# A change to a kernel

A Trainium2 kernel in raw Bass. Each change is traced through the code before it is run; then its result is given, and at the end why.

## The inputs

From the reference program:

~~~python
D_MODEL = 1024
BATCH = 1
SEQ = 256
DEPTH = 2
N_MIXERS = 2
N_HEADS = 8
HEAD_DIM = D_MODEL // N_HEADS
DIFF_HALF = HEAD_DIM // 2
MOBA_BLOCK = 256
MOBA_TOPK = 3
Q_BLOCK = 128
D_FF = -(-8 * D_MODEL // (3 * 256)) * 256
N_BUCKETS = 32
MAX_EXACT = N_BUCKETS // 2
MAX_DISTANCE = 2048
N_MOBA_LAYERS = (DEPTH + 1) // 2
N_DIFF_LAYERS = DEPTH // 2
RMS_EPS = 1e-6
NEG_INF = -1e30
DEPTH_2 = 1
D_MIX = D_MODEL
D_POOL = D_MIX // 2
D_LRU = D_MIX - D_POOL
POOL_WINDOWS = (2, 4, 8, 16)
N_POOL_GROUPS = len(POOL_WINDOWS)
POOL_GROUP_WIDTH = D_POOL // N_POOL_GROUPS
LRU_HEADS = 8
LRU_BLOCK = D_LRU // LRU_HEADS
CONV_WIDTH = 4
LRU_C = 8.0
D_FF_2 = 4 * D_MODEL
PLE_DIM = 256
D_IN_PROJ = D_POOL + D_LRU + D_LRU
_drawn_inputs = setup_inputs
def setup_inputs(seed=0):
    out = dict(first_inputs(seed))
    for name, value in second_inputs(seed + 1).items():
        if name != "x":
            out[name + "_2"] = value
    return out
def setup_inputs(seed=0):
    import zlib
    import numpy as np
    out = dict(_drawn_inputs(seed))
    spreads = {}
    factors = {'pool_b_2': 8.0,
     'pool_scale_2': 3.873,
     'conv_b_2': 8.0,
     'gate_a_b_2': 64.0,
     'gate_x_b_2': 64.0,
     'norm_ple_g_2': 36.693,
     'b_ple_gate_2': 200.0}
    for name, (base, spread) in spreads.items():
        noise = np.random.default_rng([zlib.crc32(name.encode()), seed]).standard_normal(out[name].shape)
        drawn = base * np.exp(spread * noise) if base else spread * noise
        out[name] = __import__('jax').numpy.asarray(drawn.astype(out[name].dtype))
    for name, factor in factors.items():
        out[name] = (out[name] * factor).astype(out[name].dtype)
    return out
~~~

## The kernel

This version passes the check below. Parts that the changes do not touch are left out, as marked.

~~~python
import math
from contextlib import ExitStack
import numpy as np
import concourse.bass as bass
from concourse import mybir
F32 = mybir.dt.float32
F32R = mybir.dt.float32r
BF16 = mybir.dt.bfloat16
ACT = mybir.ActivationFunctionType
ALU = mybir.AluOpType
AX_X = mybir.AxisListType.X
P = 128
D = 1024
KT = D // P
S = 256
ST = S // P
DEPTH = 2
HEADS = 8
HD = D // HEADS
HALF = HD // 2
D_FF = -(-8 * D // (3 * 256)) * 256
# ... lines 22 to 33 left out
LRU_BLOCK = 64
D_FF_2 = 4 * D
PLE = 256
RING = 3
SLAB = 2048
PAIRS = HEADS // 2
FF_CHUNKS = D_FF // 256
UP_CHUNKS = D_FF_2 // 256
PER_LAYER = 3 * PAIRS + KT // 2 + 3 * FF_CHUNKS
ATTN = [l * PER_LAYER for l in range(DEPTH)]
OPROJ = [a + 3 * PAIRS for a in ATTN]
FFN = [o + KT // 2 for o in OPROJ]
# ... lines 46 to 51 left out
SH_A, SC_A, G_A, SH_F, SC_F, G_F = range(6)
ADA_RING = 3
FLIP_BANKS = [4, 5, 6, 7, 3, 2]
MISC = 3
FF_ACC = [4, 5, 6, 7]
OP_ACC = [0, 1, 2, 7]
ROW_C = 6 * DEPTH * KT
R_NORM, R_MIX, R_MLP, R_PLE, R_FINAL, R_PLE_B, R_CONV_W, R_CONV_B, R_GA_B = 0, 64, 72, 80, 88, 96, 104, 120, 124
# ... lines 60 to 63 left out
class Slab:
    def __init__(self, first, stride=0, i=0):
        self.first, self.stride, self.i = first, stride, i
    def __add__(self, k):
        return Slab(self.first + k, self.stride, self.i)
    @property
    def place(self):
        return self.first % RING
    @property
    def turn(self):
        return self.first // RING + (self.stride // RING) * self.i if self.stride else self.first // RING
    def plus(self, k):
        return self.first + k + self.stride * self.i if self.stride else self.first + k
# ... lines 77 to 92 left out
def build(nc, x, c, rel_bias, ada_w, ada_b, norm_g, moba_w_qkv, moba_w_o, diff_w_qkv, diff_w_o, diff_lambda,
# ... lines 94 to 96 left out
    V, A, T, G = nc.vector, nc.scalar, nc.tensor, nc.gpsimd
    ds = bass.ds
    LINE = 3 * P
    line_dram = nc.dram_tensor("bias_line", (HEADS, LINE), F32, kind="Internal").ap()
    with ExitStack() as ctx:
        def sb(name, shape, dt=F32):
            return ctx.enter_context(nc.sbuf_tensor(name, shape, dt))
        def sem(name):
            return ctx.enter_context(nc.semaphore(name))
        raw = sb("raw", [P, RING, SLAB])
        w_hi = sb("w_hi", [P, RING, SLAB], F32R)
        w_lo = sb("w_lo", [P, RING, SLAB], F32R)
        ada_raw = sb("ada_raw", [P, ADA_RING, 2, D])
        ada_sum = sb("ada_sum", [P, 3, D])
        xt = sb("xt", [P, KT, S])
        y = sb("y", [P, KT, S])
        sq = sb("sq", [P, 2, 2, S])
        h_hi = sb("h_hi", [P, KT, S], F32R)
        h_lo = sb("h_lo", [P, KT, S], F32R)
        o_hi = sb("o_hi", [P, KT, S], F32R)
        o_lo = sb("o_lo", [P, KT, S], F32R)
        silu_g = sb("silu_g", [P, 2, S])
        hid = sb("hid", [P, 2, S])
        hid_hi = sb("hid_hi", [P, 2, S], F32R)
        hid_lo = sb("hid_lo", [P, 2, S], F32R)
        qkv = sb("qkv", [P, 3, 2, S])
        bias = sb("bias", [P, HEADS, LINE])
# ... lines 124 to 130 left out
        ones = sb("ones", [P, P])
# ... lines 132 to 135 left out
        gain = sb("gain", [P, 4 * DEPTH, KT])
        rms = sb("rms", [P, S])
        rstd = sb("rstd", [P, S])
# ... lines 139 to 141 left out
        eps = sb("eps", [P, 1])
# ... lines 143 to 159 left out
        xb, gate_r, gate_i, a_t, th, mult = (view(n) for n in range(6))
        bias_flat = bias[:].rearrange("p a b -> p (a b)")
# ... lines 162 to 171 left out
        out_tok = ada_raw[:, 0]
        x_tok = y[:].rearrange("p a b -> p (a b)").rearrange("p (t d) -> p t d", t=ST)
        ps = ctx.enter_context(nc.psum_tensor("ps", [P, 8, 512], F32))
        def acc(banks, t):
# ... lines 176 to 181 stand in the diff
        c_pair_ready = sem("c_pair_ready")
        rows_loaded, small_loaded, x_loaded = sem("rows_loaded"), sem("small_loaded"), sem("x_loaded")
        rowsA_loaded = sem("rowsA_loaded")
        ident_step, const_ready, diag_zero = sem("ident_step"), sem("const_ready"), sem("diag_zero")
        tab_turned, tab_ready, c_ready = sem("tab_turned"), sem("tab_ready"), sem("c_ready")
        rel_turned, rel_ready, line_zero, line_ready, line_stored, bias_loaded = (
            sem(n) for n in ("rel_turned", "rel_ready", "line_zero", "line_ready", "line_stored", "bias_loaded"))
        x_turned, x_ready = sem("x_turned"), sem("x_ready")
# ... lines 190 to 196 stand in the diff
        pt_done, pt_act, pt_dve, pv_done, o_hi_ready, o_ready = (
            sem(n) for n in ("pt_done", "pt_act", "pt_dve", "pv_done", "o_hi_ready", "o_ready"))
        head_copied, head_sq, head_sum, head_rms, head_rstd, head_norm = (
            sem(n) for n in ("head_copied", "head_sq", "head_sum", "head_rms", "head_rstd", "head_norm"))
# ... lines 201 to 212 left out
        p_turned, p_hi_ready, p_lo_ready = (sem(n) for n in ("p_turned", "p_hi_ready", "p_lo_ready"))
        proj_done, proj_out, gate_out, gate_mixed = (
            sem(n) for n in ("proj_done", "proj_out", "gate_out", "gate_mixed"))
        final_ready, final_turned, final_out, stored = (
            sem(n) for n in ("final_ready", "final_turned", "final_out", "stored"))
# ... lines 218 to 223 stand in the diff
            return w.rearrange("(j k p) n -> p j k n", p=P, k=2)[:, ds(j, 1)].rearrange("p j k n -> p (j k) n")
# ... lines 225 to 232 left out
        def _(sp):
# ... lines 234 to 246 stand in the diff
                (rowsB, R_PLE, KT, row_tiles(norm_ple_g_2[0])), (rowsB, R_FINAL, KT, row_tiles(norm_final_g_2)),
# ... lines 248 to 254 left out
            )
# ... lines 256 to 262 stand in the diff
                with sp.Fori(1, PAIRS) as j:
                    for t in range(3):
                        load(Slab(ATTN[l] + t, 3, j), cols(w_qkv[l], j * 256 + t * D), False)
# ... lines 266 to 281 left out
            for g, w in enumerate((gate_a_w_2, gate_x_w_2)):
                for hh in range(2):
                    at = slice(hh * LRU_BLOCK, (hh + 1) * LRU_BLOCK)
# ... lines 285 to 302 left out
            for t in range(ST):
                sp.wait_ge(out_act, t + 1)
                sp.wait_ge(out_dve, t + 1)
                sp.dma_start(out[0, t * P:(t + 1) * P, :], out_tok[:, t]).then_inc(stored, 16)
            sp.wait_ge(stored, 16 * ST)
# ... lines 308 to 318 stand in the diff
                            pattern=[[-1, P]], channel_multiplier=1).then_inc(ident_step, 1)
            G.memset(flip[:], 0.0).then_inc(ident_step, 1)
            pool.wait_ge(ident_step, 3)
# ... lines 322 to 329 stand in the diff
                last = G.tensor_copy(line[:, a:b], rel_t[:, k:k + 1].to_broadcast([HEADS, b - a]))
# ... lines 331 to 334 left out
            for first, at, width in ((0, 0, S), (P, S, P)):
                src = bass.AP(line_dram.tensor, first, [[1, P], [LINE, HEADS], [1, width]])
# ... lines 337 to 353 left out
        def _(pe):
# ... lines 355 to 358 left out
            def col_slab(n, h_base=None):
                pe.wait_ge(slab_lo, n.plus(1))
                wh, wl = as_cols(w_hi[:, n.place]), as_cols(w_lo[:, n.place])
                for k in range(KT):
                    if h_base is not None:
                        pe.wait_ge(h_ready, h_base + k + 1)
                    for o in range(2):
                        cs = slice(o * P, o * P + P)
# ... lines 367 to 378 left out
            def row_slab(n, banks, hi, lo, first, final):
                pe.wait_ge(slab_lo, n.plus(1))
                wh, wl = as_rows(w_hi[:, n.place]), as_rows(w_lo[:, n.place])
                for t in range(KT):
                    cs = slice(t * P, t * P + P)
# ... lines 384 to 389 left out
            def sum_squares(norm):
                for b in range(KT // 2):
                    pe.wait_ge(sq_ready, 4 * norm + b + 1)
                    for o in range(2):
# ... lines 394 to 401 stand in the diff
                last.then_inc(ada_reduced, 1)
            def clear_acc(banks):
                for b in banks:
                    T.matmul(ps[:, b], zeros[:, 0:P], zeros[:], start=True, stop=True, skip_group_check=True)
# ... lines 406 to 421 left out
            T.transpose(ps[:, 2, 0:P], rowsB, ident[:]).then_inc(tab_turned, 1)
            pe.wait_ge(tab_ready, 1)
            T.transpose(ps[:, 0, 0:R_SUBLN + 1], rowsC[0:R_SUBLN + 1, :], ident[0:R_SUBLN + 1, 0:R_SUBLN + 1])\
# ... lines 425 to 440 stand in the diff
                    pe.wait_ge(p_ready, pairs)
                    for hh in range(2):
                        u, b = hh * units, 5 + hh
# ... lines 444 to 446 left out
                def attend(pairs):
                    pe.wait_ge(qkv_out, pairs * 3)
                    v = qkv[:, 2]
                    for hh in range(2):
                        pe.wait_ge((pt_act, pt_dve)[hh], pairs)
                        hs = slice(hh * HD, hh * HD + HD)
                        T.matmul(ps[:, MISC, hh * S:(hh + 1) * S], v[:, 0, hs], pt[:, hh, 0:S],
                                 start=True, stop=False, skip_group_check=True)
# ... lines 455 to 463 stand in the diff
                    q, k = qkv[:, 0], qkv[:, 1]
                    for hh in range(2):
                        for cc in range(units):
                            if l == 0:
                                rs = slice(0, P)
                                late, early = ps[:, 4, hh * S:(hh + 1) * S], ps[:, 5, hh * P:(hh + 1) * P]
# ... lines 470 to 476 stand in the diff
                def pair(j, n, first):
                    pairs = j + PAIRS * l
                    col_slab(n, 8 * 2 * l if first else None)
                    col_slab(n + 1)
                    if not first:
                        turn_probs(pairs)
# ... lines 483 to 498 stand in the diff
                        attend(pairs)
                        if l == 0:
                            pe.wait_ge(ada_acc, 2 * 20)
                            reduce_mods(5, 3)
# ... lines 503 to 517 stand in the diff
                col_slab(Slab(FFN[l]), 8 * (2 * l + 1))
                col_slab(Slab(FFN[l] + 1))
                if l == 0:
                    pe.wait_ge(ada_acc, 2 * 24)
                    reduce_mods(MISC, 1)
                with pe.Fori(0, (FF_CHUNKS - 1) // 2) as i:
                    for c2 in range(2):
# ... lines 525 to 528 left out
                        if l == 0 and c2 == 1:
                            pe.wait_ge(ada_acc, i * 8 + 2 * 28)
                            pe.wait_ge(mod_ready, i + 6)
                            reduce_mods(MISC, 1)
                        down(n + 2, i * 2 + (FF_CHUNKS * l + c2 + 1), False)
                down(Slab(FFN[l] + 3 * FF_CHUNKS - 1), FF_CHUNKS * (l + 1), True)
                sum_squares(3 + 4 * l)
                sum_squares(4 + 4 * l)
            hb = 8 * 4
            for s in range(4):
                if s == 3:
                    pe.wait_ge(mix_out, 1)
# ... lines 541 to 547 stand in the diff
                                    xb[:, t], start=True, stop=True)
# ... lines 549 to 601 left out
        def _(act):
            def split_hi(n):
# ... lines 604 to 608 left out
                A.activation(w_hi[:, n.place], raw[:, n.place], ACT.Copy).then_inc(slab_hi, 1)
            def norm(k, src, wait):
                A.preload_act_table(ACT.Sqrt)
                for b in range(KT // 2):
# ... lines 613 to 626 stand in the diff
                    if shift is None:
                        A.activation(h_hi[:, t], y[:, t], ACT.Copy).then_inc(h_hi_ready, 1)
# ... lines 629 to 631 left out
            act.wait_ge(tab_ready, 1)
            A.activation(c_act[:], tabA[:, ROW_C:ROW_C + KT], ACT.Silu).then_inc(c_ready, 1)
            for b in range(4):
                act.wait_ge(x_turned, b + 1)
# ... lines 636 to 647 stand in the diff
                    act.wait_ge(s_negmax, pairs)
                    for u in range(2 * units):
                        A.activation(prob[:, u, 0:S], prob[:, u, 0:S], ACT.Exp, bias=maxes[:, 0, u:u + 1],
                                     accum_out=sums[:, 0, u:u + 1])
                        last = A.activation(prob[:, u, S:S + P], prob[:, u, S:S + P], ACT.Exp,
                                            bias=maxes[:, 1, u:u + 1], accum_out=sums[:, 1, u:u + 1])
                    last.then_inc(s_exp, 1)
# ... lines 655 to 657 left out
                def heads_out(pairs, at):
                    act.wait_ge(pv_done, pairs)
                    if l == 0:
                        A.activation(o_hi[:, at], ps[:, MISC], ACT.Copy).then_inc(o_hi_ready, 1)
# ... lines 662 to 708 stand in the diff
                    act.wait_ge(slab_done, n.plus(1))
                    A.activation(silu_g[:], ps[:, n.place], ACT.Silu).then_inc(silu_ready, 1)
# ... lines 711 to 719 left out
                with act.Fori(0, (FF_CHUNKS - 1) // 2) as i:
                    for c2 in range(2):
# ... lines 722 to 725 left out
                        split_hi(n + 4)
# ... lines 727 to 733 stand in the diff
                    act.wait_ge(lam_step, 2)
                    A.activation(lam_s[:, 2:4], lam_s[:, 0:2], ACT.Exp).then_inc(lam_exp, 1)
                    act.wait_ge(lruc_step, 2)
                    A.activation(lruc[:, 2], lruc[:, 1], ACT.Exp).then_inc(lruc_exp, 1)
# ... lines 738 to 813 left out
            for j in range(4):
# ... lines 815 to 817 left out
                for o in range(2):
                    t = 2 * j + o
                    last = A.activation(gate[:, o], ps[:, (PLE_GATE + j) % RING, o * S:(o + 1) * S], ACT.Sigmoid,
                                        bias=tabB[:, R_PLE_B + t:R_PLE_B + t + 1])
# ... lines 822 to 828 left out
        def _(dve):
            def split_lo(n):
                if n.first >= N_SLABS:
                    return
# ... lines 833 to 854 stand in the diff
            def gain_of(i):
                l, k = i // 4, i % 4
                g = 6 * l + (SC_A, G_A, SC_F, G_F)[k]
                dve.wait_ge(mod_ready, g + 1)
                V.scalar_tensor_tensor(out=gain[:, i], in0=mods[:, g], scalar=1.0 if k % 2 == 0 else 0.0,
                                       in1=tabB[:, R_NORM + i * KT:R_NORM + (i + 1) * KT], op0=ALU.add,
                                       op1=ALU.mult).then_inc(gain_ready, 1)
            def inverse_rms(k):
# ... lines 863 to 870 stand in the diff
                        V.tensor_tensor(h_lo[:, t], y[:, t], h_hi[:, t].bitcast(F32), ALU.subtract)\
                            .then_inc(h_ready, 1)
                    else:
                        V.scalar_tensor_tensor(out=h_lo[:, t], in0=y[:, t], scalar=mods[:, shift, t:t + 1],
                                               in1=h_hi[:, t].bitcast(F32), op0=ALU.add, op1=ALU.subtract)\
                            .then_inc(h_ready, 1)
                for t in range(KT):
                    V.scalar_tensor_tensor(out=y[:, t], in0=xt[:, t], scalar=gains[:, t:t + 1], in1=rstd[:],
# ... lines 879 to 897 stand in the diff
                add_pair(i, 3)
            def add_pair(i, b):
                dve.wait_ge(y_scaled, 8 * i + 2 * b + 2)
# ... lines 901 to 916 left out
            for m in range(8):
                if m == 4:
                    dve.wait_ge(tab_turned, 2)
                    V.tensor_copy(tabB[:], ps[:, 2, 0:P]).then_inc(tab_ready, 1)
# ... lines 921 to 934 stand in the diff
                def biased(pairs, h0):
                    dve.wait_ge(s_done, pairs)
                    if l == 0:
                        V.tensor_tensor(prob[:, 0:2, 0:S], ps[:, 4].rearrange("p (h s) -> p h s", h=2),
                                        bias[:, ds(h0, 2), 0:S], ALU.add)
                        last = V.tensor_tensor(prob[:, 0:2, S:S + P], ps[:, 5, 0:S].rearrange("p (h s) -> p h s", h=2),
                                               bias[:, ds(h0, 2), S:S + P], ALU.add)
                    else:
                        for hh in range(2):
                            for cc in range(2):
# ... lines 945 to 951 stand in the diff
                    dve.wait_ge(s_biased, pairs)
                    U = 2 * units
                    V.tensor_reduce(sums[:, 0, 0:U], prob[:, 0:U, 0:S], AX_X, ALU.max)
                    V.tensor_reduce(sums[:, 1, 0:U], prob[:, 0:U, S:S + P], AX_X, ALU.max).then_inc(s_max, 1)
                    dve.wait_ge(s_max, pairs)
                    V.tensor_scalar(maxes[:, :, 0:U], sums[:, :, 0:U], -1.0, None, ALU.mult).then_inc(s_negmax, 1)
                def normalised(pairs, j):
                    U = 2 * units
                    dve.wait_ge(s_exp, pairs)
                    V.reciprocal(rsums[:, :, 0:U], sums[:, :, 0:U]).then_inc(s_rsum, 1)
                    dve.wait_ge(s_rsum, pairs)
                    if l == 0:
                        for u in range(2):
                            for part, at in ((0, slice(0, S)), (1, slice(S, S + P))):
                                last = V.tensor_scalar(prob[:, u, at], prob[:, u, at], rsums[:, part, u:u + 1],
                                                       None, ALU.mult)
                        last.then_inc(p_ready, 1)
                        return
                    V.tensor_scalar(rsums[:, :, 1:4:2], rsums[:, :, 1:4:2], neg_lam[:, 0:1], None, ALU.mult)\
                        .then_inc(s_mixed, 1)
                    dve.wait_ge(s_mixed, j * 2 - 1)
                    for hh in range(2):
                        for part, at in ((0, slice(0, S)), (1, slice(S, S + P))):
                            u = 2 * hh + 1
                            last = V.tensor_scalar(prob[:, u, at], prob[:, u, at], rsums[:, part, u:u + 1],
                                                   None, ALU.mult)
                    last.then_inc(s_mixed, 1)
                    dve.wait_ge(s_mixed, j * 2)
                    for hh in range(2):
                        for part, at in ((0, slice(0, S)), (1, slice(S, S + P))):
                            u = 2 * hh
                            last = V.scalar_tensor_tensor(out=prob[:, u, at], in0=prob[:, u, at],
                                                          scalar=rsums[:, part, u:u + 1], in1=prob[:, u + 1, at],
                                                          op0=ALU.mult, op1=ALU.add)
                    last.then_inc(p_ready, 1)
# ... lines 987 to 1044 stand in the diff
                    gain_of(1)
                    gain_of(2)
                    ada_static(20, 0)
                    ada_static(21, 0)
                else:
                    mod(11, 5, 0)
# ... lines 1051 to 1057 stand in the diff
                    dve.wait_ge(slab_done, n.plus(2))
                    if not isinstance(chunk, int) or chunk > 1:
# ... lines 1060 to 1070 left out
                    ada_static(23, 0)
                split_lo(n + 3)
# ... lines 1073 to 1079 stand in the diff
                    for c2 in range(2):
# ... lines 1081 to 1087 stand in the diff
                        split_lo(n + 3)
                        if l == 0 and c2 == 0:
                            step_ada(1)
                        hidden(n, chunk)
                        split_lo(n + 4)
                        if l == 0 and c2 == 0:
# ... lines 1094 to 1100 stand in the diff
                split_lo(Slab(FFN[l] + 3 * FF_CHUNKS + 1))
                if l == 0:
# ... lines 1103 to 1106 left out
                    V.tensor_scalar(lruc[:, 0], tabC[:, R_L:R_L + CT], -1.0, None, ALU.mult).then_inc(lruc_step, 1)
                    V.tensor_scalar(subln[:], tabC[:, R_SUBLN:R_SUBLN + 1], 1.0 - LAMBDA_INIT, None, ALU.mult)
                    dve.wait_ge(lam_step, 1)
                    V.tensor_reduce(lam_s[:, 0:2], lam_prod[:], AX_X, ALU.add).then_inc(lam_step, 1)
# ... lines 1111 to 1117 stand in the diff
                    V.tensor_tensor(lam_s[:, 0:1], lam_s[:, 3:4], lam_s[:, 2:3], ALU.subtract).then_inc(lam_step, 1)
# ... lines 1119 to 1122 left out
                    done = [2]
# ... lines 1124 to 1174 left out
            src = up
            for g in range(len(POOL_WINDOWS)):
# ... lines 1177 to 1180 left out
                src = dst
# ... lines 1182 to 1288 left out
~~~

## The check

Each version is built for the chip and then run in the instruction-level simulator with its race detector on. The run must end, and the outputs must be finite and agree with the reference within bounds. A version can fail by a data race, a semaphore race, a deadlock, NaN or inf, wrong values, a read of memory that it has not written, or a refusal by the build. The simulator fills memory that was never written with NaN and refuses most reads of bytes that still belong to an earlier tile.

## Change 1, to the kernel above

~~~diff
--- before.py
+++ after.py
@@ -176,6 +176,7 @@
             return ps[:, banks[t // 2], (t % 2) * S:(t % 2) * S + S]
         slab_loaded = [sem(f"slab_loaded_{i}") for i in range(RING)]
         slab_hi, slab_lo, slab_done = sem("slab_hi"), sem("slab_lo"), sem("slab_done")
+        first_mods = [sem(f"first_mods_{i}") for i in range(6)]
         ada_loaded = [sem(f"ada_loaded_{i}") for i in range(ADA_RING)]
         ada_acc, ada_zero, ada_reduced, mod_ready, gain_ready = (
             sem(n) for n in ("ada_acc", "ada_zero", "ada_reduced", "mod_ready", "gain_ready"))
@@ -190,7 +191,7 @@
         sq_ready, sq_used, sum_done, rms_ready, rstd_ready = (
             sem(n) for n in ("sq_ready", "sq_used", "sum_done", "rms_ready", "rstd_ready"))
         h_norm, h_hi_ready, h_ready = sem("h_norm"), sem("h_hi_ready"), sem("h_ready")
-        acc_done, y_copied, y_scaled = sem("acc_done"), sem("y_copied"), sem("y_scaled")
+        acc_done, y_scaled = sem("acc_done"), sem("y_scaled")
         qkv_out, s_done, s_biased, s_max, s_negmax, s_exp, s_rsum, s_mixed, p_ready = (
             sem(n) for n in ("qkv_out", "s_done", "s_biased", "s_max", "s_negmax", "s_exp", "s_rsum",
                              "s_mixed", "p_ready"))
@@ -218,6 +219,10 @@
         out_act, out_dve, lru_in, inv_ready, rel_loaded, late_loaded = (
             sem(n) for n in ("out_act", "out_dve", "lru_in", "inv_ready", "rel_loaded", "late_loaded"))
         lam_loaded, bias_turned, bias_ready = sem("lam_loaded"), sem("bias_turned"), sem("bias_ready")
+        def first_mod_place(m):
+            if 3 <= m < 6:
+                return raw[:, m - 3].rearrange("p (k n) -> p k n", k=2), first_mods[m % 6]
+            return ada_raw[:, (m + 1) % ADA_RING], first_mods[m % 6]
         def cols(w, start):
             return w.rearrange("(k p) n -> p k n", p=P)[:, :, ds(start, 256)]
         def rows(w, j):
@@ -234,13 +239,24 @@
             def load(n, src, by_rows):
                 if n.stride or n.first >= RING:
                     sp.wait_ge(slab_lo, n.plus(1 - RING))
+                else:
+                    sp.wait_ge(ada_acc, 2 * (n.first + 4))
                 place = raw[:, n.place]
                 sp.dma_start(as_rows(place) if by_rows else as_cols(place), src)\
                     .then_inc(slab_loaded[n.place], 16)
             sp.dma_start(rowsA[0:ROW_C, :], ada_b.rearrange("l (t p) -> (l t) p", p=P)).then_inc(rowsA_loaded, 16)
             sp.dma_start(rowsA[ROW_C:ROW_C + KT, :], row_tiles(c[0])).then_inc(rowsA_loaded, 16)
             sp.dma_start(rel_rows[:], rel_bias).then_inc(rel_loaded, 16)
+            def first_mod(m):
+                buffer, done = first_mod_place(m)
+                if m >= 6:
+                    sp.wait_ge(ada_acc, 2 * (m - 5))
+                sp.dma_start(buffer, rows(ada_w[0][:, ds(m // 4 * D, D)], m % 4)).then_inc(done, 16)
+            first_mod(0)
+            first_mod(1)
             sp.dma_start(x_tok, x[0].rearrange("(t p) d -> p t d", p=P)).then_inc(x_loaded, 16)
+            for m in range(2, 6):
+                first_mod(m)
             vectors = (
                 (rowsB, R_NORM, 4 * DEPTH * KT, norm_g.rearrange("l n (t p) -> (l n t) p", p=P)),
                 (rowsB, R_MIX, KT, row_tiles(norm_mix_g_2[0])), (rowsB, R_MLP, KT, row_tiles(norm_mlp_g_2[0])),
@@ -256,7 +272,8 @@
             assert len(vectors) == N_VECTORS
             for dst, r, n, src in vectors:
                 sp.dma_start(dst[r:r + n, :], src).then_inc(rows_loaded, 16)
-            sp.wait_ge(ada_loaded[2], 16 * 2)
+            first_mod(6)
+            first_mod(7)
             for l in range(DEPTH):
                 for t in range(3):
                     load(Slab(ATTN[l] + t), cols(w_qkv[l], t * D), False)
@@ -308,11 +325,8 @@
         @block.gpsimd
         def _(pool):
             def load_ada(l, kp, col, place, need):
-                if need is not None:
-                    pool.wait_ge(ada_acc, need)
+                pool.wait_ge(ada_acc, need)
                 pool.dma_start(ada_raw[:, place], rows(ada_w[l][:, ds(col, D)], kp)).then_inc(ada_loaded[place], 16)
-            for m in range(3):
-                load_ada(0, m % 4, 0, (m + 1) % 3, None)
             G.memset(ident[:], 0.0).then_inc(ident_step, 1)
             pool.wait_ge(ident_step, 1)
             G.affine_select(out=ident[:], in_=ident[:], compare_op=ALU.not_equal, fill=1.0, base=0,
@@ -322,8 +336,6 @@
             G.affine_select(out=flip[:], in_=flip[:], compare_op=ALU.not_equal, fill=1.0, base=1 - P,
                             pattern=[[1, P]], channel_multiplier=1).then_inc(ident_step, 1)
             G.memset(line[:], NEG_INF).then_inc(line_zero, 1)
-            for m in range(3, 8):
-                load_ada(0, m % 4, (m // 4) * D, (m + 1) % 3, 2 * (m - 2))
             pool.wait_ge(line_zero, 1)
             pool.wait_ge(rel_ready, 1)
             for a, b, k in bucket_runs():
@@ -394,8 +406,8 @@
                         last = T.matmul(ps[:, MISC, 0:S], ones[:], sq[:, b % 2, o], start=b == 0 and o == 0,
                                         stop=b == 3 and o == 1)
                     last.then_inc(sq_used, 1)
-            def reduce_mods(bank, slots):
-                for s in range(slots):
+            def reduce_mods(bank, slots, first=0):
+                for s in range(first, slots):
                     for t in range(KT):
                         last = T.matmul(ps[:, bank, s * KT + t:s * KT + t + 1], ada_sum[:, s, t * P:(t + 1) * P],
                                         ones[:, 0:1], start=True, stop=True)
@@ -425,16 +437,19 @@
                 .then_inc(tab_turned, 1)
             pe.wait_ge(const_ready, 3)
             sum_squares(0)
-            pe.wait_ge(ada_acc, 2 * 8)
             pe.wait_ge(rel_ready, 1)
-            reduce_mods(1, 2)
+            pe.wait_ge(ada_acc, 2 * 4)
+            reduce_mods(1, 1)
             pe.wait_ge(ident_step, 4)
             pe.wait_ge(bias_loaded, 32)
             pe.wait_ge(x_ready, 4)
             pe.wait_ge(rms_ready, 1)
+            pe.wait_ge(tab_ready, 3)
             for b, bank in enumerate(FLIP_BANKS):
                 T.matmul(ps[:, bank], flip[:], bias_flat[:, b * 512:(b + 1) * 512], start=True, stop=True)\
                     .then_inc(bias_turned, 1)
+            pe.wait_ge(ada_acc, 2 * 8)
+            reduce_mods(0, 2, 1)
             for l in range(DEPTH):
                 units = 1 + l
                 def turn_probs(pairs):
@@ -455,9 +470,9 @@
                         last = T.matmul(ps[:, MISC, hh * S + P:(hh + 1) * S], v[:, 1, hs], pt[:, hh, S:S + P],
                                         start=False, stop=True, skip_group_check=True)
                     last.then_inc(pv_done, 1)
-                def head_squares(pairs, bank):
+                def head_squares(pairs):
                     pe.wait_ge(head_sq, pairs)
-                    T.matmul(ps[:, bank], ones[:], silu_g[:].rearrange("p a b -> p (a b)"), start=True, stop=True)\
+                    T.matmul(ps[:, MISC], ones[:], silu_g[:].rearrange("p a b -> p (a b)"), start=True, stop=True)\
                         .then_inc(head_sum, 1)
                 def scores(need):
                     pe.wait_ge(qkv_out, need)
@@ -470,7 +485,7 @@
                             else:
                                 rs = slice(cc * HALF, (cc + 1) * HALF)
                                 late = ps[:, 4 + cc, hh * S:(hh + 1) * S]
-                                early = ps[:, (6, MISC)[cc], hh * P:(hh + 1) * P]
+                                early = ps[:, 6 + cc, hh * P:(hh + 1) * P]
                             T.matmul(late, q[rs, hh, P:S], k[rs, hh, :], start=True, stop=True)
                             last = T.matmul(early, q[rs, hh, 0:P], k[rs, hh, 0:P], start=True, stop=True)
                     last.then_inc(s_done, 1)
@@ -483,16 +498,16 @@
                         attend(pairs)
                     elif l == 0:
                         pe.wait_ge(bias_ready, 6)
+                    scores(pairs * 3 + 2)
+                    if l and not first:
+                        head_squares(j)
                     v_slab(n + 2)
-                    if l and not first:
-                        head_squares(j, 7)
-                    scores(pairs * 3 + 2)
                 pair(0, Slab(ATTN[l]), True)
                 with pe.Fori(1, PAIRS) as j:
                     pair(j, Slab(ATTN[l], 3, j), False)
                 pairs = PAIRS * (l + 1)
-                pe.wait_ge(o_ready, pairs - 1)
                 pe.wait_ge(qkv_out, pairs * 3)
+                pe.wait_ge(s_biased, pairs)
                 for j in range(KT // 2):
                     if j == 2:
                         turn_probs(pairs)
@@ -503,15 +518,14 @@
                         else:
                             pe.wait_ge(ada_acc, 2 * 48)
                             reduce_mods(5, 1)
-                            head_squares(4, 4)
-                    if j == 3:
-                        pe.wait_ge(o_ready, pairs)
+                            head_squares(PAIRS)
+                    pe.wait_ge(o_ready, PAIRS * l + j + 1)
                     js = slice(2 * j, 2 * j + 2)
                     row_slab(Slab(OPROJ[l] + j), OP_ACC, o_hi[:, js], o_lo[:, js], j == 0, j == 3)
                 sum_squares(1 + 4 * l)
-                pe.wait_ge(y_copied, 4 * (2 * l + 1))
+                sum_squares(2 + 4 * l)
+                pe.wait_ge(y_scaled, 8 * (2 * l + 1))
                 clear_acc(FF_ACC)
-                sum_squares(2 + 4 * l)
                 def down(n, chunks, final):
                     pe.wait_ge(hid_lo_ready, chunks)
                     row_slab(n, FF_ACC, hid_hi[:], hid_lo[:], False, final)
@@ -541,7 +555,7 @@
                 col_slab(Slab(MIX_IN + s), hb if s == 0 else None)
             pe.wait_ge(conv_done, 1)
             pe.wait_ge(late_loaded, 16 * N_LATE)
-            pe.wait_ge(y_copied, 16)
+            pe.wait_ge(y_scaled, 32)
             for g in range(2):
                 for t in range(CT):
                     last = T.matmul(ps[:, 4 + 2 * g + t // 2, (t % 2) * S:(t % 2) * S + S], small_w[:, g, t],
@@ -613,14 +627,19 @@
                     wait(b)
                     if 4 * k + b >= 2:
                         act.wait_ge(sq_used, 4 * k + b - 1)
-                    A.activation(sq[:, b % 2], src[:, 2 * b:2 * b + 2], ACT.Square).then_inc(sq_ready, 1)
+                    A.activation(sq[:, b % 2], src(b), ACT.Square).then_inc(sq_ready, 1)
                 act.wait_ge(sq_used, 4 * k + 4)
                 A.activation(rms[:], ps[:, MISC, 0:S], ACT.Sqrt, bias=eps[:, 0:1], scale=1.0 / D)\
                     .then_inc(rms_ready, 1)
             def norm_x(k, update):
-                norm(k, xt, lambda b: act.wait_ge(x_ready, 4 * update + b + 1))
-            def norm_y(k, i):
-                norm(k, y, lambda b: act.wait_ge(y_copied, 4 * i + b + 1))
+                norm(k, lambda b: xt[:, 2 * b:2 * b + 2], lambda b: act.wait_ge(x_ready, 4 * update + b + 1))
+            def norm_y(k, i, banks, slab):
+                def complete(b):
+                    if b < 3:
+                        act.wait_ge(acc_done, 3 * i + b + 1)
+                    else:
+                        act.wait_ge(slab_done, slab + 1)
+                norm(k, lambda b: ps[:, banks[b]].rearrange("p (o s) -> p o s", o=2), complete)
             def h_high(i, shift):
                 for t in range(KT):
                     act.wait_ge(h_norm, 8 * i + t + 1)
@@ -636,12 +655,12 @@
                 A.activation(xt[:, 2 * b:2 * b + 2], ps[:, 4 + b], ACT.Copy).then_inc(x_ready, 1)
             act.wait_ge(const_ready, 3)
             norm_x(0, 0)
+            for b, bank in enumerate(FLIP_BANKS):
+                act.wait_ge(bias_turned, b + 1)
+                A.activation(bias_flat[:, b * 512:(b + 1) * 512], ps[:, bank], ACT.Copy).then_inc(bias_ready, 1)
             split_hi(Slab(0))
             split_hi(Slab(1))
             h_high(0, SH_A)
-            for b, bank in enumerate(FLIP_BANKS):
-                act.wait_ge(bias_turned, b + 1)
-                A.activation(bias_flat[:, b * 512:(b + 1) * 512], ps[:, bank], ACT.Copy).then_inc(bias_ready, 1)
             for l in range(DEPTH):
                 units = 1 + l
                 def exps(pairs):
@@ -662,47 +681,48 @@
                     else:
                         A.activation(hid[:], ps[:, MISC], ACT.Copy).then_inc(head_copied, 1)
                         A.activation(silu_g[:], ps[:, MISC], ACT.Square).then_inc(head_sq, 1)
-                def heads_norm(j, at, bank):
+                def heads_rms(j):
                     act.wait_ge(head_sum, j)
-                    A.activation(sq[:, 0], ps[:, bank], ACT.Sqrt, bias=eps[:, 0:1], scale=1.0 / HD)\
+                    A.activation(sq[:, 0], ps[:, MISC], ACT.Sqrt, bias=eps[:, 0:1], scale=1.0 / HD)\
                         .then_inc(head_rms, 1)
+                def heads_hi(j, at):
                     act.wait_ge(head_norm, j)
                     A.activation(o_hi[:, at], hid[:], ACT.Copy).then_inc(o_hi_ready, 1)
                 def pair(j, n, first):
                     pairs = j + PAIRS * l
-                    if not first:
-                        exps(pairs)
                     split_hi(n + 2)
                     act.wait_ge(slab_done, n.plus(1))
                     A.activation(qkv[:, 0], ps[:, n.place], ACT.Copy, scale=(HALF if l else HD) ** -0.5)\
                         .then_inc(qkv_out, 1)
                     split_hi(n + 3)
+                    act.wait_ge(slab_done, n.plus(2))
+                    A.activation(qkv[:, 1], ps[:, (n + 1).place], ACT.Copy).then_inc(qkv_out, 1)
                     if not first:
                         copy_turned(pairs)
-                    act.wait_ge(slab_done, n.plus(2))
-                    A.activation(qkv[:, 1], ps[:, (n + 1).place], ACT.Copy).then_inc(qkv_out, 1)
+                        heads_out(pairs, ds(2 * j - 2, 2))
                     split_hi(n + 4)
-                    if not first:
-                        heads_out(pairs, ds(2 * j - 2, 2))
+                    if l and not first:
+                        heads_rms(j)
+                    exps(pairs + 1)
                     act.wait_ge(slab_done, n.plus(3))
                     A.activation(qkv[:, 2], ps[:, (n + 2).place], ACT.Copy).then_inc(qkv_out, 1)
                     if l and not first:
-                        heads_norm(j, ds(2 * j - 2, 2), 7)
+                        heads_hi(j, ds(2 * j - 2, 2))
                 pair(0, Slab(ATTN[l]), True)
                 with act.Fori(1, PAIRS) as j:
                     pair(j, Slab(ATTN[l], 3, j), False)
                 pairs = PAIRS * (l + 1)
                 n = Slab(OPROJ[l])
-                exps(pairs)
                 split_hi(n + 2)
                 split_hi(n + 3)
                 copy_turned(pairs)
                 heads_out(pairs, slice(6, 8))
                 if l:
-                    heads_norm(4, slice(6, 8), 4)
+                    heads_rms(PAIRS)
+                    heads_hi(PAIRS, slice(6, 8))
                 split_hi(n + 4)
                 split_hi(n + 5)
-                norm_y(1 + 4 * l, 2 * l)
+                norm_y(1 + 4 * l, 2 * l, OP_ACC, OPROJ[l] + 3)
                 norm_x(2 + 4 * l, 2 * l + 1)
                 h_high(2 * l + 1, 6 * l + SH_F)
                 def gated(n, chunk):
@@ -727,7 +747,7 @@
                         act.wait_ge(slab_done, n.plus(3))
                         hidden_hi(i * 2 + (FF_CHUNKS * l + c2 + 2))
                 split_hi(Slab(FFN[l] + 3 * FF_CHUNKS + 1))
-                norm_y(3 + 4 * l, 2 * l + 1)
+                norm_y(3 + 4 * l, 2 * l + 1, FF_ACC, FFN[l] + 3 * FF_CHUNKS - 1)
                 norm_x(4 + 4 * l, 2 * l + 2)
                 h_high(2 * l + 2, 6 * (l + 1) + SH_A if l == 0 else None)
                 if l == 0:
@@ -833,22 +853,27 @@
                 dve.wait_ge(slab_hi, n.plus(1))
                 V.tensor_tensor(w_lo[:, n.place], raw[:, n.place], w_hi[:, n.place].bitcast(F32),
                                 ALU.subtract).then_inc(slab_lo, 1)
-            def ada(m, place, count, slot, scalars, fresh):
-                dve.wait_ge(ada_loaded[place], count)
+            def ada(m, place, count, slot, scalars, fresh, buffer=None, loaded=None):
+                buffer = ada_raw[:, place] if buffer is None else buffer
+                dve.wait_ge(loaded or ada_loaded[place], count)
                 for k in range(2):
                     if fresh and k == 0:
-                        V.tensor_scalar(ada_sum[:, slot], ada_raw[:, place, k], scalars[k], None, ALU.mult)\
+                        V.tensor_scalar(ada_sum[:, slot], buffer[:, k], scalars[k], None, ALU.mult)\
                             .then_inc(ada_acc, 1)
                     else:
                         dve.wait_ge(ada_acc, m * 2 + k)
-                        V.scalar_tensor_tensor(out=ada_sum[:, slot], in0=ada_raw[:, place, k], scalar=scalars[k],
+                        V.scalar_tensor_tensor(out=ada_sum[:, slot], in0=buffer[:, k], scalar=scalars[k],
                                                in1=ada_sum[:, slot], op0=ALU.mult, op1=ALU.add)\
                             .then_inc(ada_acc, 1)
             def c_cols(kp):
                 return [c_act[:, 2 * kp + k:2 * kp + k + 1] for k in range(2)]
             def ada_static(m, slot):
-                ada(m, (m + 1) % 3, 16 * ((m + 1) // 3 + (0 if (m + 1) % 3 == 0 else 1)), slot, c_cols(m % 4),
-                    m % 4 == 0)
+                place = (m + 1) % ADA_RING
+                if m < 8:
+                    buffer, loaded = first_mod_place(m)
+                    ada(m, place, 32 if m >= 6 else 16, slot, c_cols(m % 4), m % 4 == 0, buffer, loaded)
+                else:
+                    ada(m, place, 16 * ((m + 1) // 3 - 2), slot, c_cols(m % 4), m % 4 == 0)
             def mod(g, bank, s):
                 V.tensor_tensor(mods[:, g], ps[:, bank, s * KT:(s + 1) * KT], tabA[:, g * KT:(g + 1) * KT], ALU.add)\
                     .then_inc(mod_ready, 1)
@@ -863,8 +888,9 @@
                 dve.wait_ge(rms_ready, k + 1)
                 V.reciprocal(rstd[:], rms[:]).then_inc(rstd_ready, 1)
                 dve.wait_ge(rstd_ready, k + 1)
-            def h_input(k, i, gains, shift):
-                inverse_rms(k)
+            def h_input(k, i, gains, shift, split_first=False):
+                if not split_first:
+                    inverse_rms(k)
                 def low(t):
                     dve.wait_ge(h_hi_ready, 8 * i + t + 1)
                     if shift is None:
@@ -879,19 +905,18 @@
                                            op0=ALU.mult, op1=ALU.mult).then_inc(h_norm, 1)
                     if t:
                         low(t - 1)
+                    if split_first and t == 1:
+                        split_lo(Slab(0))
                 low(KT - 1)
             def bank_done(b, sums, slab):
                 if b < 3:
                     dve.wait_ge(acc_done, 3 * sums + b + 1)
                 else:
                     dve.wait_ge(slab_done, slab + 1)
-            def add_y(k, i, banks, slab, gains):
-                for b in range(4):
-                    bank_done(b, i, slab)
-                    V.tensor_copy(y[:, 2 * b:2 * b + 2], ps[:, banks[b]]).then_inc(y_copied, 1)
+            def add_y(k, i, banks, gains):
                 inverse_rms(k)
                 for t in range(KT):
-                    V.scalar_tensor_tensor(out=y[:, t], in0=y[:, t], scalar=gains[:, t:t + 1], in1=rstd[:],
+                    V.scalar_tensor_tensor(out=y[:, t], in0=acc(banks, t), scalar=gains[:, t:t + 1], in1=rstd[:],
                                            op0=ALU.mult, op1=ALU.mult).then_inc(y_scaled, 1)
                     if t % 2 and t > 1:
                         add_pair(i, t // 2 - 1)
@@ -921,14 +946,15 @@
                     dve.wait_ge(tab_turned, 3)
                     V.tensor_copy(tabC[:, 0:R_SUBLN + 1], ps[:, 0, 0:R_SUBLN + 1]).then_inc(tab_ready, 1)
                 ada_static(m, m // 4)
-            split_lo(Slab(0))
+            inverse_rms(0)
             dve.wait_ge(ada_reduced, 1)
             dve.wait_ge(tab_ready, 3)
             mod(0, 1, 0)
-            mod(1, 1, 1)
+            dve.wait_ge(ada_reduced, 2)
+            mod(1, 0, 1)
             gain_of(0)
             dve.wait_ge(gain_ready, 1)
-            h_input(0, 0, gain[:, 0], SH_A)
+            h_input(0, 0, gain[:, 0], SH_A, split_first=True)
             split_lo(Slab(1))
             for l in range(DEPTH):
                 units = 1 + l
@@ -945,7 +971,7 @@
                                 V.tensor_tensor(prob[:, 2 * hh + cc:2 * hh + cc + 1, 0:S],
                                                 ps[:, 4 + cc:5 + cc, hh * S:(hh + 1) * S],
                                                 bias[:, ds(h0 + hh, 1), 0:S], ALU.add)
-                                u, b = 2 * hh + cc, (6, MISC)[cc]
+                                u, b = 2 * hh + cc, 6 + cc
                                 last = V.tensor_tensor(prob[:, u:u + 1, S:S + P], ps[:, b:b + 1, hh * P:(hh + 1) * P],
                                                        bias[:, ds(h0 + hh, 1), S:S + P], ALU.add)
                     last.then_inc(s_biased, 1)
@@ -987,58 +1013,61 @@
                 def copy_turned(pairs):
                     dve.wait_ge(pt_done, pairs * 2)
                     V.tensor_copy(pt[:, 1], ps[:, 6, 0:LINE]).then_inc(pt_dve, 1)
-                def heads_low(pairs, j, at):
+                def heads_low(pairs, at):
+                    dve.wait_ge(o_hi_ready, pairs)
                     if l == 0:
-                        dve.wait_ge(o_hi_ready, pairs)
                         V.tensor_tensor(o_lo[:, at], ps[:, MISC].rearrange("p (h s) -> p h s", h=2),
                                         o_hi[:, at].bitcast(F32), ALU.subtract).then_inc(o_ready, 1)
-                        return
+                    else:
+                        V.tensor_tensor(o_lo[:, at], hid[:], o_hi[:, at].bitcast(F32), ALU.subtract)\
+                            .then_inc(o_ready, 1)
+                def heads_normalised(j):
                     dve.wait_ge(head_rms, j)
                     V.reciprocal(sq[:, 1], sq[:, 0]).then_inc(head_rstd, 1)
                     dve.wait_ge(head_rstd, j)
                     V.scalar_tensor_tensor(out=hid[:], in0=hid[:], scalar=subln[:, 0:1], in1=sq[:, 1],
                                            op0=ALU.mult, op1=ALU.mult).then_inc(head_norm, 1)
-                    dve.wait_ge(o_hi_ready, pairs)
-                    V.tensor_tensor(o_lo[:, at], hid[:], o_hi[:, at].bitcast(F32), ALU.subtract).then_inc(o_ready, 1)
                 def pair(j, n, first):
                     pairs = j + PAIRS * l
-                    if not first:
-                        biased(pairs, 2 * j - 2)
                     split_lo(n + 2)
                     V.tensor_copy(c_pair[:], c_act[:, ds(2 * j, 2)]).then_inc(c_pair_ready, 1)
                     dve.wait_ge(c_pair_ready, pairs + 1)
                     cs = [c_pair[:, k:k + 1] for k in range(2)]
                     def step_ada(c3):
                         if l == 0:
-                            ada(j * 3 + (8 + c3), c3, j * 16 + 16 * (3 + (c3 > 0)), c3, cs, first)
+                            ada(j * 3 + (8 + c3), c3, j * 16 + 16, c3, cs, first)
                         elif c3 == 0:
-                            ada(j + 44, 2, j * 16 + 16 * 9, 0, cs, first)
+                            ada(j + 44, 2, j * 16 + 16 * 6, 0, cs, first)
                     step_ada(0)
-                    if not first:
-                        normalised(pairs, j)
                     split_lo(n + 3)
                     step_ada(1)
                     if not first:
                         copy_turned(pairs)
+                        if l == 0:
+                            heads_low(pairs, ds(2 * j - 2, 2))
                     split_lo(n + 4)
+                    if l == 0 and first:
+                        dve.wait_ge(bias_ready, 6)
+                    biased(pairs + 1, 2 * j)
+                    if l and not first:
+                        heads_normalised(j)
                     step_ada(2)
-                    if not first:
-                        heads_low(pairs, j, ds(2 * j - 2, 2))
-                if l == 0:
-                    dve.wait_ge(bias_ready, 6)
+                    normalised(pairs + 1, j + 1)
+                    if l and not first:
+                        heads_low(pairs, ds(2 * j - 2, 2))
                 pair(0, Slab(ATTN[l]), True)
                 with dve.Fori(1, PAIRS) as j:
                     pair(j, Slab(ATTN[l], 3, j), False)
                 pairs = PAIRS * (l + 1)
                 n = Slab(OPROJ[l])
-                biased(pairs, 2 * PAIRS - 2)
                 split_lo(n + 2)
-                normalised(pairs, 4)
                 split_lo(n + 3)
                 copy_turned(pairs)
-                heads_low(pairs, 4, slice(6, 8))
+                if l:
+                    heads_normalised(PAIRS)
+                heads_low(pairs, slice(6, 8))
                 split_lo(n + 4)
-                dve.wait_ge(ada_reduced, 2 if l == 0 else 9)
+                dve.wait_ge(ada_reduced, 3 if l == 0 else 10)
                 if l == 0:
                     for s in range(3):
                         mod(G_A + s, 5, s)
@@ -1051,7 +1080,7 @@
                     gain_of(7)
                 split_lo(n + 5)
                 dve.wait_ge(gain_ready, 3 if l == 0 else 8)
-                add_y(1 + 4 * l, 2 * l, OP_ACC, OPROJ[l] + 3, gain[:, 4 * l + 1])
+                add_y(1 + 4 * l, 2 * l, OP_ACC, gain[:, 4 * l + 1])
                 h_input(2 + 4 * l, 2 * l + 1, gain[:, 4 * l + 2], 6 * l + SH_F)
                 def hidden(n, chunk):
                     dve.wait_ge(silu_ready, chunk)
@@ -1073,7 +1102,7 @@
                 hidden(n, FF_CHUNKS * l + 1)
                 hidden_lo(FF_CHUNKS * l + 1)
                 if l == 0:
-                    dve.wait_ge(ada_reduced, 3)
+                    dve.wait_ge(ada_reduced, 4)
                     mod(G_F, MISC, 0)
                     gain_of(3)
                 with dve.Fori(0, (FF_CHUNKS - 1) // 2) as i:
@@ -1081,7 +1110,7 @@
                         n = Slab(FFN[l] + 2 + 3 * c2, 6, i)
                         chunk = i * 2 + (FF_CHUNKS * l + c2 + 2)
                         def step_ada(kp):
-                            ada(i * 4 + (24 + kp), (kp + 1) % 2, i * 32 + 16 * (9 + kp // 2), 0, c_cols(kp), kp == 0)
+                            ada(i * 4 + (24 + kp), (kp + 1) % 2, i * 32 + 16 * (6 + kp // 2 + kp % 2), 0, c_cols(kp), kp == 0)
                         split_lo(n + 2)
                         if l == 0:
                             step_ada(2 * c2) if c2 == 0 else step_ada(3)
@@ -1094,7 +1123,7 @@
                             step_ada(2)
                         hidden_lo(chunk)
                         if l == 0 and c2 == 1:
-                            dve.wait_ge(ada_reduced, i + 4)
+                            dve.wait_ge(ada_reduced, i + 5)
                             V.tensor_tensor(mods[:, ds(i + 6, 1)], ps[:, MISC:MISC + 1, 0:KT],
                                             tabA[:, ds(i * KT + 6 * KT, KT)].rearrange("p (a b) -> p a b", a=1),
                                             ALU.add).then_inc(mod_ready, 1)
@@ -1111,7 +1140,7 @@
                     dve.wait_ge(lruc_step, 1)
                     V.tensor_tensor(lruc[:, 1], tabC[:, R_L:R_L + CT], lruc[:, 0], ALU.min).then_inc(lruc_step, 1)
                     dve.wait_ge(gain_ready, 7)
-                add_y(3 + 4 * l, 2 * l + 1, FF_ACC, FFN[l] + 3 * FF_CHUNKS - 1, gain[:, 4 * l + 3])
+                add_y(3 + 4 * l, 2 * l + 1, FF_ACC, gain[:, 4 * l + 3])
                 if l == 0:
                     h_input(4, 2, gain[:, 4], 6 + SH_A)
                     dve.wait_ge(lam_exp, 1)
~~~

### Trace

1. Inventory, in diff order.
- `first_mods[0..5]` are added and `y_copied` is dropped; `first_mod_place` sends m=3..5 to `raw[0..2]`.
- SP `load` waits on `ada_acc` for slabs 0..2. SP, not Pool, issues the first eight ada loads.
- `reduce_mods` gains `first`. Slot 0 goes to bank 1 and slot 1 to bank 0.
- Head squares move to MISC (bank 3); layer-1 early scores move to 6+cc.
- PE runs scores before v_slab, and O-projection waits change.
- `norm_y` squares PSUM directly; `add_y` scales from PSUM. PE waits use `y_scaled`.
- ACT and DVE pair bodies are reordered: pair j now computes the softmax of pairs+1.
- `ada_loaded` and `ada_reduced` counts are shifted.

2. First loads. m=0,1,2 use ada_raw 1,2,0. m=6 goes to place 1 after `ada_acc`>=2 (m=0 consumed), and m=7 to place 2 after >=4. `first_mods[0]` reaches 32 for m=6, matching `32 if m >= 6 else 16`. Slab 0 overwrites raw[0] after `ada_acc`>=8, when m=3 is consumed; slabs 1 and 2 wait for 10 and 12. The rearranged view is 2x1024 = SLAB. These ranges are closed.

3. `ada_loaded` counts. Place 0 now receives m=8,11,14,17,20,23; place 1 receives 9,12,15,18,21; place 2 receives 10,13,16,19,22. Pair j needs j*16+16 in each. m=20 needs 16*(7-2)=80, its fifth. m=23 needs 96, its sixth. FFN kp=0..3 need 6,7,7,8 units on places 1,0,1,0, as the formula gives. Layer 1 place 2 starts at its sixth. The Pool's remaining calls are left out.

4. Startup banks. Does `reduce_mods(0, 2, 1)` overwrite tabC's source? `pe.wait_ge(tab_ready, 3)` stands before it. The flip into bank 2 has the same wait, and bank 3 has `rms_ready`. `mod(1, 0, 1)` reads columns 8..15 after `ada_reduced`>=2. The later numbers 3, 4, i+5 and 10 follow from one extra increment. ACT copies the flips before split_hi(0); PE reaches the flips after `ada_acc`>=8, which needs no slab. No cycle appears.

5. Pair order, trip j=0. ACT copies q and k (`qkv_out` 2), PE scores waits for 2, and DVE biased(1) waits `s_done` 1. ACT exps(1) waits `s_negmax` 1, and normalised(1,1) gives `p_ready` 1. PE v_slab needs slab_lo 3, issued at the start of the DVE pair. Trip j=1: turn_probs(1) waits `p_ready` 1, both copies are made, and attend(1) waits for them; only then do scores write banks 4 and 5. The bias guard `bias_ready` 6 stands on PE and DVE. Trip j=3 gives biased(4), and the tail turns pair 4 at row slab 2 with `o_ready` 3 already earned. No deadlock is found.

6. Layer 1 reuse. Can ACT overwrite `hid` while DVE's late `heads_low` reads it? normalised raises `p_ready` before that read, but attend also waits `pt_dve`, which DVE raises in the next copy_turned after `heads_low`. That closes it. Head squares overwrite MISC after `head_sq`. The next attend needs probabilities that depend on exps, issued after heads_rms. Bank 7 is read by biased before O-projection's new `pe.wait_ge(s_biased, pairs)`.

7. PSUM norm operands. `ps[:, banks[b]]` is 512 wide, viewed as 2x256, the shape of `sq[:, b % 2]`. In `add_y`, in0 is the only PSUM tensor; the Trainium skill's PSUM page permits one PSUM input to VectorE. PE clears FF_ACC only after `y_scaled` 8*(2l+1), and the mixer gates wait for 32. These accumulator reads are ordered.

8. Which orders did removing `y_copied` remove? Formerly DVE had to copy all sums before ACT squared them, so `sq_ready` implied DVE had reached `add_y`. Now ACT waits `acc_done` and `slab_done`, both from PE. MISC must be checked at each `sum_squares`.
- At sum_squares(1), PE has waited `o_ready` 4, after DVE's MISC read in `heads_low`. Safe.
- At sum_squares(3), layer 0, the preceding MISC user is the last FFN modulation.

9. Final FFN trip, i=4, c2=1. PE waits `mod_ready` 10, executes `reduce_mods(MISC, 1)`, then down for chunk 10. DVE performs `hidden_lo(11)`, then waits `ada_reduced` 9, then reads `ps[:, MISC:MISC + 1, 0:KT]`, raising `mod_ready` to 11. PE's final down waits `hid_lo_ready` 11, an increment before that MISC read. Next comes `sum_squares(3)`, writing `ps[:, MISC, 0:S]`, columns containing 0:8.

10. Could another chain cover that read? Final down needs slab 48, so slab_lo 49; in the last trip n=45, and DVE's split_lo(48) precedes hidden_lo. ACT's split_hi(50) needs its load, which SP gates at slab_lo 48, also earlier. ACT then squares after `acc_done` 4..6 and `slab_done` 49, all PE events. Its `sq_used` waits are PE events too. `sum_squares` waits only `sq_ready`. No printed wait reaches `mod_ready` 11 or a later DVE increment.

11. The intervening down matmuls make the old read likely to finish sooner in time, but time is not an order. The old chain ran through `y_copied`, after the modulation in DVE program order. The PSUM page asks for semaphore guarding by bank and quadrant; here even the bytes overlap. Layer 1 has no modulation in this loop, so it lacks this pair.

12. Other norm callers and hidden aliases are in left-out lines and support no claim. Counts and the attention reorder otherwise close. The ranked finding is the unordered pair of DVE's last modulation read in bank 3 and PE's sum_squares(3) write. It is met at the end of layer 0. A detector working from semaphore order is expected to report a data race; favourable timing would leave the values right.

Verdict before the run: it fails with a data race (chance of passing: 32 in 100).

### Result

The version failed with a data race.

~~~text
PsumBankConflict: PSUM bank conflict (core 0): PE WRITE(ps) and the earlier DVE READ(ps) both use PSUM bank 3, partitions 0-31, and nothing orders them: the earlier instruction is DVE instruction #281 and engine PE is only synchronized with DVE instructions through #280.
Prior Instruction I-5505 : DVE TensorTensor out=[dt.float32@mods_set:R[DVE_tmp_5520][[96, 128], [1, 8]]] in=[dt.float32@ps_set+1536:[[4096, 128], [1, 8]], dt.float32@tabA_set:R[DVE_tmp_5512][[128, 128], [1, 8]]] op=AluOpType.add  update:S[mod_ready]++1
Current Instruction I-1729 :  PE Matmult wait:S[sq_ready]>=13 out=[dt.float32@ps_set+1536:[[4096, 128], [1, 256]]] in=[dt.float32@sq_set:[[1024, 128], [1, 256]], dt.float32@ones_set:[[128, 128], [1, 128]]] start_tensor_calc=True stop_tensor_calc=False tile_size=(128, 128) tile_position=(0, 0) 
~~~

## Trying a fix

Step 9 of the trace found this. I-5505 is DVE's last FFN modulation, instruction #281, reading bank 3; I-1729, waiting `sq_ready` 13 = 4*3+1, opens `sum_squares(3)`. PE holds DVE only through #280, so it needs `mod_ready` 11 before that write.

~~~diff
--- before.py
+++ after.py
@@ -547,4 +547,6 @@
                         down(n + 2, i * 2 + (FF_CHUNKS * l + c2 + 1), False)
                 down(Slab(FFN[l] + 3 * FF_CHUNKS - 1), FF_CHUNKS * (l + 1), True)
+                if l == 0:
+                    pe.wait_ge(mod_ready, 11)
                 sum_squares(3 + 4 * l)
                 sum_squares(4 + 4 * l)
~~~

`mod_ready` counts two startup mods, three from bank 5, one for `G_F` and five loop trips: 11, raised by the read itself. The `ada_reduced` 9 that DVE awaits is earned before PE's final `down`, so no cycle appears. Layer 1 has no such read, and its early scores left MISC. The main risk is a second fault in layer 1 or the mixer, which the stopped run never reached, partly in left-out lines. Chance of passing: 80 in 100.

The patched version passed the check.

The run confirms the added wait and shows no later fault in layer 1 or the mixer; the patched version was not run on a chip. The patch cures the fault: PE now waits for the read itself. It gives up only PE's freedom to begin the square sums before that read. Another place is DVE's `hidden_lo(chunk)`, which could follow the modulation when `c2` is 1, but that would hold back the next `down` on every layer 0 trip, and it was not run.

## Why change 1 failed

The Trainium skill's PSUM page gives the chip rule: a PE write and a VectorE read in one bank and quadrant together raise an error and can return wrong data. Before the change, ACT's square waited for `y_copied`, which DVE raised after the modulation read in program order. Now the square waits only for PE's `acc_done`, `slab_done` and `sq_used`, and none of them is ordered after that read.

The trace in hindsight. The verdict was right, and by the right cause. Steps 9 and 10 decided it, and they hold. The message confirms the pair named in step 12. The patched version's pass, with only this wait added, supports the trace's closing of the load counts, the startup banks and the attention reorder in the simulator. Steps 3 and 12 noted left-out lines (the Pool's remaining loads, other norm callers) and rested no fault on them. The trace named no second fault, and the run showed none.

To carry over. When a change deletes an instruction together with its semaphore, list the earlier reads and writes of that engine that the semaphore also ordered, through program order, before another engine's access to the same bytes or the same PSUM bank and quadrant. Find for each such pair an order that remains, on the last loop trip too.
